# A change to a kernel

A Trainium2 kernel in Tile for eight cores. Each change is traced through the code before it is run; then its result is given, and at the end why.

## The inputs

From the reference program:

~~~python
D_MODEL = 1024
BATCH = 1
SEQ = 1024
DEPTH = 2
EXPAND = 2
D_INNER = EXPAND * D_MODEL
N_HEADS = 8
HEAD_QK = D_MODEL // N_HEADS
HEAD_V = D_INNER // N_HEADS
QK_W = N_HEADS * HEAD_QK
CONV_K = 4
CHUNK = 64
NORM_EPS = 1e-6
N_MIXERS = 2
N_GDN = (DEPTH + 1) // 2
N_MLSTM = DEPTH // 2
GDN_IN = 2 * QK_W + 2 * D_INNER + 2 * N_HEADS
MLSTM_IN = 2 * QK_W + 3 * D_INNER + 2 * N_HEADS
kernel_name = 'hybrid_gdn_mlstm_interleaved'
_drawn_inputs = setup_float32
def setup_float32(seed: int = 0) -> dict:
    key = jax.random.key(0)
    ks = jax.random.split(key, 16)
    nrm = jax.random.normal
    x = nrm(ks[0], (BATCH, SEQ, D_MODEL), jnp.float32)
    norm_w = 1.0 + 0.02 * nrm(ks[1], (DEPTH, D_MODEL), jnp.float32)
    final_norm_w = 1.0 + 0.02 * nrm(ks[2], (D_MODEL,), jnp.float32)
    gdn_w_in = nrm(ks[3], (N_GDN, D_MODEL, GDN_IN), jnp.float32) * D_MODEL ** -0.5
    gdn_conv_w = nrm(ks[4], (N_GDN, CONV_K, 2 * QK_W + D_INNER), jnp.float32) * CONV_K ** -0.5
    gdn_a_log = jnp.log(jax.random.uniform(ks[5], (N_GDN, N_HEADS), jnp.float32, 1.0, 16.0))
    dt = jnp.exp(jax.random.uniform(ks[6], (N_GDN, N_HEADS), jnp.float32, jnp.log(1e-3), jnp.log(1e-1)))
    gdn_dt_bias = dt + jnp.log(-jnp.expm1(-dt))
    gdn_norm_w = 1.0 + 0.02 * nrm(ks[7], (N_GDN, HEAD_V), jnp.float32)
    gdn_w_out = nrm(ks[8], (N_GDN, D_INNER, D_MODEL), jnp.float32) * D_INNER ** -0.5
    mlstm_w_in = nrm(ks[9], (N_MLSTM, D_MODEL, MLSTM_IN), jnp.float32) * D_MODEL ** -0.5
    mlstm_conv_w = nrm(ks[10], (N_MLSTM, CONV_K, 2 * QK_W), jnp.float32) * CONV_K ** -0.5
    mlstm_i_bias = 0.1 * nrm(ks[11], (N_MLSTM, N_HEADS), jnp.float32)
    mlstm_f_bias = jnp.linspace(3.0, 6.0, N_HEADS, dtype=jnp.float32)[None, :] + 0.1 * nrm(ks[12], (N_MLSTM, N_HEADS), jnp.float32)
    mlstm_norm_w = 1.0 + 0.02 * nrm(ks[13], (N_MLSTM, HEAD_V), jnp.float32)
    mlstm_w_out = nrm(ks[14], (N_MLSTM, D_INNER, D_MODEL), jnp.float32) * D_INNER ** -0.5
    return {'x': x, 'norm_w': norm_w, 'final_norm_w': final_norm_w,
            'gdn_w_in': gdn_w_in, 'gdn_conv_w': gdn_conv_w, 'gdn_a_log': gdn_a_log, 'gdn_dt_bias': gdn_dt_bias,
            'gdn_norm_w': gdn_norm_w, 'gdn_w_out': gdn_w_out,
            'mlstm_w_in': mlstm_w_in, 'mlstm_conv_w': mlstm_conv_w, 'mlstm_i_bias': mlstm_i_bias,
            'mlstm_f_bias': mlstm_f_bias, 'mlstm_norm_w': mlstm_norm_w, 'mlstm_w_out': mlstm_w_out}
def setup_float32(seed=0):
    import zlib
    import numpy as np
    out = dict(_drawn_inputs(seed))
    spreads = {}
    factors = {'final_norm_w': 7.719, 'gdn_norm_w': 5.015, 'mlstm_i_bias': 64.0, 'mlstm_norm_w': 33.368}
    for name, (base, spread) in spreads.items():
        noise = np.random.default_rng([zlib.crc32(name.encode()), seed]).standard_normal(out[name].shape)
        drawn = base * np.exp(spread * noise) if base else spread * noise
        out[name] = __import__('jax').numpy.asarray(drawn.astype(out[name].dtype))
    for name, factor in factors.items():
        out[name] = (out[name] * factor).astype(out[name].dtype)
    return out
def setup_inputs():
    return {k: jnp.asarray(v).astype(jnp.bfloat16) for k, v in setup_float32(0).items()}
~~~

## The kernel

This version passes the check below. Parts that the changes do not touch are left out, as marked.

~~~python
from concourse import mybir
import concourse.bass as bass
import numpy as np
import ml_dtypes
BF = mybir.dt.bfloat16
F32 = mybir.dt.float32
I32 = mybir.dt.int32
ACT = mybir.ActivationFunctionType
OP = mybir.AluOpType
LV = [1, 2, 4, 8, 16, 32, 64]
EPS = 1e-6
QS = 128.0 ** -0.5
LN2 = 0.6931471805599453
def input_shard_spec():
    return {}
def _consts():
    ident = np.eye(128, dtype=np.float32)
    masks = np.zeros((128, 7, 64), np.float32)
    i = np.arange(128)
    for l, b in enumerate(LV):
        c = np.arange(64)
        masks[:, l, :] = ((i[:, None] // (2 * b)) == (c[None, :] // b)) & (((i[:, None] // b) % 2) == 1)
    cb = np.concatenate([ident, masks.reshape(128, 448)], 1).astype(ml_dtypes.bfloat16)
    U = np.triu(np.ones((128, 128), np.float32))
    PS = (i[:, None] % 64 == i[None, :] % 64).astype(np.float32)
    PS4 = (i[:, None] % 32 == i[None, :] % 32).astype(np.float32)
    cf = np.concatenate([ident, U, PS, PS4], 1).astype(np.float32)
    return cb, cf
def kernel(tc, ins, outs):
    nc = tc.nc
    G = [list(range(8))]
    V, S, P, T = nc.vector, nc.scalar, nc.gpsimd, nc.tensor
# ... lines 33 to 36 left out
    with tc.sbuf_pool(name="k", bufs=1) as kp, tc.sbuf_pool(name="w", bufs=2) as wp, \
            tc.psum_pool(name="ps", bufs=1) as pp_, \
            tc.block(schedule_with_timeline_sim=True):
        def pj(shape=(128, 512), dt=F32, name="pj"):
            return pp_.tile(list(shape), dt, name=name, tag="pj", bufs=2)
        def pjo(c, shape):
            return pj(shape) if c % 2 == 1 else pp_.tile(list(shape), F32, name="pjo", tag="o")
        def mm(shape, dt=F32, name="mm"):
            return pp_.tile(list(shape), dt, name=name, tag="mm", bufs=1)
        def iv(shape, dt=F32, name="iv"):
            return pp_.tile(list(shape), dt, name=name, tag="iv", bufs=2)
        def ob(shape, dt=F32, name="ob"):
            return pp_.tile(list(shape), dt, name=name, tag="ob", bufs=1)
        def act(out, in_, f, bias=0.0, scale=1.0, accum_out=None):
            return S.activation(out=out, in_=in_, func=f, bias=bias, scale=scale, accum_out=accum_out)
        x = ins["x"]
        xth = [kp.tile([128, 4, 1024], BF, name=f"xt{h}", tag="xt", bufs=1) for h in range(2)]
# ... lines 54 to 56 left out
        w1qkv = kp.tile([128, 8, 512], BF, name="w1qkv", tag="w1qkv")
        w1z = kp.tile([128, 8, 256], BF, name="w1z")
        w1g = kp.tile([128, 8, 2], BF, name="w1g")
        w2z = kp.tile([128, 8, 258], BF, name="w2z")
        w2qk = kp.tile([128, 8, 256], BF, name="w2qk")
        wo1 = [kp.tile([128, 4, 1024], BF, name=f"wo1{i}", tag="wo", bufs=4) for i in range(4)]
        cb = kp.tile([128, 576], BF, name="cb")
        cf = kp.tile([128, 512], F32, name="cf")
        rowsA = kp.tile([16, 128], BF, name="rowsA")
        nwb = kp.tile([128, 2, 256], BF, name="nwb")
        rowsB = kp.tile([24, 128], BF, name="rowsB")
        grow = kp.tile([1, 4], BF, name="grow")
        frow = kp.tile([128, 512], BF, name="frow")
        frow4 = kp.tile([128, 256], BF, name="frow4")
        xr = [kp.tile([128, 512], BF, name=f"xr{h}") for h in range(2)]
        D = nc.sync.dma_start
# ... lines 73 to 75 left out
        P.dma_start(out=rowsA[0:16, :], in_=ins["norm_w"].rearrange("l (k p) -> (l k) p", p=128))
# ... lines 77 to 80 left out
        def qk_cols(w, m):
            return w.rearrange("p k (a m i) -> p k a m i", a=2, m=2)[:, :, :, m, :]
# ... lines 83 to 92 left out
        D(out=rowsB[8:16, :], in_=cw1[:, bass.ds(pid * 256 + 2048, 256)].rearrange("t (m c) -> m t c", m=2))
        for m in range(2):
            D(out=rowsB[16:24, 64 * m:64 * m + 64],
              in_=cw2[:, bass.ds(pid * 128 + m * 1024, 128)].rearrange("t (a i) -> a t i", a=2))
        D(out=w1qkv[:, :, 256:512], in_=w1d[:, :, bass.ds(pid * 256 + 2048, 256)])
        D(out=nwb[:, 0, :], in_=ins["gdn_norm_w"][0].partition_broadcast(128))
        D(out=nwb[:, 1, :], in_=ins["mlstm_norm_w"][0].partition_broadcast(128))
        D(out=w1z[:], in_=w1d[:, :, bass.ds(pid * 256 + 4096, 256)])
        for c in range(4, 8):
            D(out=xt[c], in_=x[0, c * 128:(c + 1) * 128, :])
        for ch in range(2):
            D(out=xr[0][64 * ch:64 * ch + 64, :],
              in_=x[0, :, ch * 512:(ch + 1) * 512][bass.ds(pid * 64, 64), :])
        for ch in range(4):
            for q in range(2):
                D(out=xr[1][32 * ch:32 * ch + 32, q * 256:(q + 1) * 256],
                  in_=x[0, :, ch * 256:(ch + 1) * 256][bass.ds(pid * 32 + (512 + q * 256), 32), :])
        wod1 = ins["gdn_w_out"][0].rearrange("(k p) n -> p k n", p=128)
        wod2 = ins["mlstm_w_out"][0].rearrange("(k p) n -> p k n", p=128)
        for kk in range(4):
            D(out=wo1[kk][:], in_=wod1[:, 4 * kk:4 * kk + 4, :])
        for m in range(2):
            for a in range(2):
                D(out=qk_cols(w2qk[:], m)[:, :, a, :], in_=w2d[:, :, bass.ds(pid * 128 + (m * 1024 + a * 64), 64)])
        D(out=w2z[:, :, 0:256], in_=w2d[:, :, bass.ds(pid * 256 + 6144, 256)])
        with nc.allow_non_contiguous_dma(reason="gate columns"):
            D(out=w2z[:, :, 256:257], in_=w2d[:, :, bass.ds(pid + 8192, 1)], allow_slow_non_contiguous=True)
            D(out=w2z[:, :, 257:258], in_=w2d[:, :, bass.ds(pid + 8200, 1)], allow_slow_non_contiguous=True)
        fw = ins["final_norm_w"]
        for ch in range(2):
            D(out=frow[64 * ch:64 * ch + 64, :],
              in_=fw[ch * 512:(ch + 1) * 512].partition_broadcast(64))
        for ch in range(4):
            D(out=frow4[32 * ch:32 * ch + 32, :],
              in_=fw[ch * 256:(ch + 1) * 256].partition_broadcast(32))
        ident = cb[:, 0:128]
        masks = cb[:, 128:576]
        identf = cf[:, 0:128]
        U = cf[:, 128:256]
        PS = cf[:, 256:384]
        PS4 = cf[:, 384:512]
        ones = kp.tile([128, 1], BF, name="ones")
        onesf = kp.tile([128, 128], F32, name="onesf")
        lnc = kp.tile([128, 1], F32, name="lnc")
        V.memset(ones[:], 1.0)
        V.memset(onesf[:], 1.0)
        V.memset(lnc[:], float(np.log(0.25 * QS)))
        epsc = kp.tile([128, 1], F32, name="epsc")
        V.memset(epsc[:], EPS)
        Xb = []
        for l in range(7):
            t = kp.tile([128, 512], BF, name=f"Xb{l}")
            P.tensor_copy(out=t[:].rearrange("p (c i) -> p c i", c=4), in_=ident.unsqueeze(1).broadcast_to([128, 4, 128]))
            Xb.append(t)
        Sg = kp.tile([128, 5, 256], BF, name="Sg")
        V.memset(Sg[:, 0, :], 0.0)
        Sm = kp.tile([128, 3, 257], BF, name="Sm")
        P.memset(Sm[:, 0, :], 0.0)
        vaug = [kp.tile([128, 4, 257], BF, name=f"vaug{h}") for h in range(2)]
        for h in range(2):
            P.memset(vaug[h][:, :, 256:257], 1.0)
        mcar = kp.tile([1, 1], F32, name="mcar")
        V.memset(mcar[:], 0.0)
        uid = [0]
        def sm(n, dt=F32):
            uid[0] += 1
            return kp.tile([128, n], dt, name=f"sm{uid[0]}")
        def tt(out, a, b, op, e=None):
            (e or V).tensor_tensor(out=out, in0=a, in1=b, op=op)
        def ts(out, a, s1, s2, o0, o1, e=None):
            (e or V).tensor_scalar(out=out, in0=a, scalar1=s1, scalar2=s2, op0=o0, op1=o1)
        def stt(out, a, s, b, o0, o1, accum_out=None):
            V.scalar_tensor_tensor(out=out, in0=a, scalar=s, in1=b, op0=o0, op1=o1, accum_out=accum_out)
        def seed(y, xin):
            V.tensor_scalar(out=y.bitcast(I32), in0=xin.bitcast(I32), scalar1=-0.5, scalar2=1597463007.0,
                            op0=OP.mult, op1=OP.add)
        def rsqrt(xin, n, steps=2):
            y, a = sm(n), sm(n)
            seed(y[:], xin)
            for _ in range(steps):
                stt(a[:], y[:], -0.5, y[:], OP.mult, OP.mult)
                tt(a[:], a[:], xin, OP.mult)
                stt(y[:], a[:], 1.5, y[:], OP.add, OP.mult)
            return y[:]
        def s1(tag):
            return wp.tile([128, 1], F32, name=tag, tag=tag, bufs=3)
        def rsqrt1(xin):
            y, xh = s1("ry"), s1("rx")
            seed(y[:], xin)
            V.tensor_scalar(out=xh[:], in0=xin, scalar1=-0.5, scalar2=None, op0=OP.mult)
            for it in range(2):
                a, y2 = s1(f"ra{it}"), s1(f"rb{it}")
                ts(a[:], y[:], xh[:], y[:], OP.mult, OP.mult)
                ts(y2[:], a[:], 1.5, y[:], OP.add, OP.mult)
                y = y2
            return y[:]
        def warm(n, lhsT, rhs, tag):
            pd = pp_.tile([128, 512], F32, name="warm", tag=tag)
            for _ in range(n):
                T.matmul(pd[:, 0:rhs.shape[-1]], lhsT, rhs, start=True, stop=True)
        def log1pexp_negabs(y, n):
            ab, u, l, e, p = sm(n), sm(n), sm(n), sm(n), sm(n)
            stt(ab[:], y, -1.0, y, OP.mult, OP.min)
            act(u[:], ab[:], ACT.Exp)
            ts(l[:], u[:], LN2 - 1.0, 1.0, OP.mult, OP.add)
            tt(l[:], l[:], u[:], OP.mult)
            for _ in range(2):
                act(e[:], l[:], ACT.Exp, scale=-1.0)
                stt(p[:], u[:], 1.0, e[:], OP.add, OP.mult)
                stt(l[:], l[:], -1.0, p[:], OP.add, OP.add)
            return l[:]
        warm(16, Sg[:, 0, 0:128], Sg[:, 0, :], "o")
        colsA = kp.tile([128, 16], F32, name="colsA")
        colsB = kp.tile([128, 24], F32, name="colsB")
        prA = mm([128, 16], BF)
        T.transpose(prA[:], rowsA[:], ident[0:16, 0:16])
        V.tensor_copy(out=colsA[:], in_=prA[:])
        onesrow = kp.tile([1, 128], BF, name="onesrow")
        V.memset(onesrow[:], 1.0)
        P.tensor_scalar(out=nwb[:, 0, :], in0=nwb[:, 0, :], scalar1=0.5, scalar2=0.0, op0=OP.mult, op1=OP.add)
        P.tensor_scalar(out=nwb[:, 1, :], in0=nwb[:, 1, :], scalar1=0.25, scalar2=0.0, op0=OP.mult, op1=OP.add)
        dg = kp.tile([128, 24, 64], BF, name="dg")
        def gate_consts():
            pg = mm([128, 4])
            T.matmul(pg[:], onesrow[:], grow[:], start=True, stop=True)
            V.tensor_copy(out=gb[:], in_=pg[:])
            act(nea[:], gb[:, 0:1], ACT.Exp)
            V.tensor_scalar(out=nea[:], in0=nea[:], scalar1=-1.0, scalar2=None, op0=OP.mult)
        def conv_consts():
            prB = mm([128, 24], BF)
            T.transpose(prB[:], rowsB[:], ident[0:24, 0:24])
            V.tensor_copy(out=colsB[:], in_=prB[:])
            for n in range(24):
                P.tensor_scalar(out=dg[:, n, :], in0=PS[:, 0:64], scalar1=colsB[:, n:n + 1], scalar2=0.0, op0=OP.mult, op1=OP.add)
        gb = kp.tile([128, 4], F32, name="gb")
        nea = kp.tile([128, 1], F32, name="nea")
        W2 = {}
        def load2():
            w2vo = kp.tile([128, 8, 512], BF, name="w2vo")
            W2["vo"] = w2vo
            D(out=w2vo[:, :, 0:256], in_=w2d[:, :, bass.ds(pid * 256 + 2048, 256)])
            D(out=w2vo[:, :, 256:512], in_=w2d[:, :, bass.ds(pid * 256 + 4096, 256)])
        W2["wo"] = [None] * 4
        def load_wo2(kk, tag, bufs, gate=None):
            W2["wo"][kk] = kp.tile([128, 4, 1024], BF, name=f"wo2{kk}", tag=tag, bufs=bufs)
            if gate is None:
                D(out=W2["wo"][kk][:], in_=wod2[:, 4 * kk:4 * kk + 4, :])
            else:
                with tc.issue_after(gate.ins):
                    D(out=W2["wo"][kk][:], in_=wod2[:, 4 * kk:4 * kk + 4, :])
        hT1 = kp.tile([128, 8, 1024], BF, name="hT1")
        rbs, r4s, rhs_ = [], [], []
        def x_stage(hf):
            ssq = sm(4)
            def sumsq(c):
                h = wp.tile([128, 1024], BF, name="hx", tag=("dif", "vT")[c % 2], bufs=1)
                if c == 1 or (c == 3 and hf == 1):
                    stt(h[:], xt[4 * hf + c], 1.0, xt[4 * hf + c], OP.mult, OP.mult, accum_out=ssq[:, c:c + 1])
                else:
                    act(h[:], xt[4 * hf + c], ACT.Square, accum_out=ssq[:, c:c + 1])
            for c in range(3):
                sumsq(c)
            for k2 in range(4):
                ph = (iv if hf == 0 and k2 >= 2 else pj)([128, 2, 512], BF)
                for k1 in range(2):
                    k = 2 * k2 + k1
                    for c in range(4):
                        T.transpose(ph[:, k1, c * 128:(c + 1) * 128], xt[4 * hf + c][:, k * 128:(k + 1) * 128], ident)
                for k1 in range(2):
                    k = 2 * k2 + k1
                    o = hT1[:, k, hf * 512:(hf + 1) * 512]
                    if k1 == 0:
                        ev = S.activation(out=o, in_=ph[:, k1, :], func=ACT.Copy, bias=0.0, scale=colsA[:, k:k + 1])
                    else:
                        V.tensor_scalar(out=o, in0=ph[:, k1, :], scalar1=colsA[:, k:k + 1], scalar2=None, op0=OP.mult)
            with tc.issue_after(ev.ins):
                sumsq(3)
            v = sm(4)
            ts(v[:], ssq[:], 1.0 / 1024, EPS, OP.mult, OP.add)
            r4 = rsqrt(v[:], 4)
            r4s.append(r4)
            rh = sm(4)
            V.tensor_scalar(out=rh[:], in0=r4, scalar1=0.5, scalar2=None, op0=OP.mult)
            rhs_.append(rh)
        def rstd_rows(hf):
            r4 = r4s[hf]
            pr = mm([128, 4, 128])
            for c in range(4):
                T.matmul(pr[:, c, :], r4[:, c:c + 1].to_broadcast([128, 128]), identf, start=True, stop=True)
            rb = wp.tile([128, 512], F32, name="rb", tag="rb", bufs=1)
            S.copy(out=rb[:], in_=pr[:].rearrange("p c i -> p (c i)"))
            rbs.append(rb)
        def conv_silu(pre, m, dgi, outs_):
            pcs = [pj(), pj()]
            for t in range(4):
                for h in range(2):
                    for r in range(2):
                        rs = slice(64 * r, 64 * r + 64)
                        T.matmul(pcs[r][64 * h:64 * h + 64, :], dg[rs, (dgi + h) * 4 + t, :], pre[rs, m + h, t:t + 512],
                                 start=(t == 0), stop=(t == 3), tile_position=(64 * r, 64 * h), skip_group_check=True)
            for r in (1, 0):
                th = wp.tile([128, 512], BF, name="th", tag="th")
                act(th[:], pcs[r][:], ACT.Tanh, scale=0.5)
                stt(outs_[r], th[:], 1.0, pcs[r][:], OP.add, OP.mult)
        pres = [kp.tile([128, n, 515], BF, name=f"pre{i}", tag="pre", bufs=2) for i, n in ((0, 4), (1, 4))]
        def mk_pre(i):
            if i >= 2:
                pres.append(kp.tile([128, 2, 515], BF, name=f"pre{i}", tag="pre", bufs=2))
            if i % 2 == 0:
                P.memset(pres[i][:, :, 0:3], 0.0)
            else:
                V.tensor_copy(out=pres[i][:, :, 0:3], in_=pres[i - 1][:, :, 512:515])
            return pres[i]
        hT2 = [kp.tile([128, 4096], BF, name=f"hT2{h}") for h in range(2)]
        snd = [kp.tile([128, 1024], BF, name=f"snd{h}", tag="snd", bufs=2) for h in range(4)]
        rcv = [kp.tile([128, 1024], BF, name=f"rcv{h}") for h in range(2)] * 2
        h2T = [kp.tile([128, 512], BF, name=f"h2T{h}", tag="h2T", bufs=2) for h in range(2)]
        on = [kp.tile([128, 512], BF, name=f"on{h}", tag="h2T", bufs=2) for h in range(2)]
        og = [hT1[:, 4 * h:4 * h + 4, :].rearrange("p a (b f) -> p (a b) f", b=2) for h in range(2)]
        x1 = [kp.tile([128, 512], F32, name=f"x1{h}") for h in range(2)]
        def gdn(hf, cc):
            hs = slice(hf * 512, hf * 512 + 512)
            qk = wp.tile([128, 2, 512], BF, name="qk", tag="qk")
            vT = wp.tile([128, 2, 512], BF, name="vT", tag="vT", bufs=1)
            def proj1(m):
                pp = pj()
                for k in range(8):
                    T.matmul(pp[:], w1qkv[:, k, m * 128:(m + 1) * 128], hT1[:, k, hs], start=(k == 0), stop=(k == 7))
                tt(pre1[:, m, 3:515], pp[:], rbs[hf][:], OP.mult)
            zs = wp.tile([128, 4, 256], BF, name="zs", tag="zs")
            gt = sm(8)
            gtv = gt[:].rearrange("p (c g) -> p c g", g=2)
            pgt = mm([128, 8])
            for c in range(4):
                for k in range(8):
                    T.matmul(pgt[:, 2 * c:2 * c + 2], hT1[:, k, hf * 512 + c * 128:hf * 512 + (c + 1) * 128], w1g[:, k, :],
                             start=(k == 0), stop=(k == 7))
            tt(gtv, pgt[:].rearrange("p (c g) -> p c g", g=2), r4s[hf].unsqueeze(2).broadcast_to([128, 4, 2]), OP.mult)
            if hf == 0:
                gate_consts()
            rstd_rows(hf)
            if hf == 0:
                conv_consts()
            def zproj():
                for c in range(4):
                    pz = pj([128, 256])
                    for k in range(8):
                        T.matmul(pz[:], hT1[:, k, hf * 512 + c * 128:hf * 512 + (c + 1) * 128], w1z[:, k, :],
                                 start=(k == 0), stop=(k == 7))
                    th = wp.tile([128, 256], BF, name="thz", tag="thz", bufs=1)
                    act(th[:], pz[:], ACT.Tanh, scale=rhs_[hf][:, c:c + 1])
                    stt(zs[:, c, :], th[:], 1.0, pz[:], OP.add, OP.mult)
                    tt(zs[:, c, :], zs[:, c, :], nwb[:, 0, :], OP.mult, P)
            pre1 = mk_pre(hf)
            proj1(1)
            proj1(0)
            y, g, beta = sm(4), sm(4), sm(4)
            V.tensor_scalar(out=y[:], in0=gtv[:, :, 0], scalar1=gb[:, 1:2], scalar2=None, op0=OP.add)
            l = log1pexp_negabs(y[:], 4)
            stt(g[:], y[:], 0.0, l, OP.max, OP.add)
            V.tensor_scalar(out=g[:], in0=g[:], scalar1=nea[:], scalar2=None, op0=OP.mult)
            act(beta[:], gtv[:, :, 1], ACT.Tanh, scale=0.5)
            ts(beta[:], beta[:], 0.5, 0.5, OP.mult, OP.add)
            pgc = mm([128, 8])
            T.matmul(pgc[:, 0:4], U, g[:], start=True, stop=True)
            T.matmul(pgc[:, 4:8], onesf[:], g[:], start=True, stop=True)
            gc = sm(8)
            V.tensor_copy(out=gc[:], in_=pgc[:])
            gtot = gc[:, 4:8]
            ngc, egc, egt, ekd = sm(4), sm(4), sm(4), sm(4)
            V.tensor_scalar(out=ngc[:], in0=gc[:, 0:4], scalar1=-1.0, scalar2=None, op0=OP.mult)
            act(egc[:], gc[:, 0:4], ACT.Exp)
            act(egt[:], gtot, ACT.Exp)
            tt(ekd[:], gtot, gc[:, 0:4], OP.subtract)
            act(ekd[:], ekd[:], ACT.Exp)
            prb = mm([128, 4, 128])
            for c in range(4):
                T.matmul(prb[:, c, :], g[:, c:c + 1].to_broadcast([128, 128]), U, start=True, stop=True)
            egb = wp.tile([128, 512], BF, name="egb", tag="egb", bufs=1)
            act(egb[:], prb[:].rearrange("p c i -> p (c i)"), ACT.Exp)
            E = wp.tile([128, 4, 128], BF, name="E", tag="E", bufs=1)
            dif = wp.tile([128, 4, 128], F32, name="dif", tag="dif", bufs=1)
            for c in range(4):
                V.tensor_scalar(out=dif[:, c, :], in0=prb[:, c, :], scalar1=ngc[:, c:c + 1], scalar2=0.0,
                                op0=OP.add, op1=OP.min)
            act(E[:], dif[:], ACT.Exp)
            P.affine_select(out=E[:], in_=E[:], pattern=[[0, 4], [1, 128]], compare_op=OP.is_ge, fill=0.0,
                            base=0, channel_multiplier=-1)
            conv_silu(pre1, 0, 0, [qk[:, 0, :], qk[:, 1, :]])
            def ssq_cols(m):
                sq = wp.tile([128, 512], BF, name="sq1", tag="sq1", bufs=1)
                act(sq[:], qk[:, m, :], ACT.Square)
                pq = mm([128, 4])
                for c in range(4):
                    T.matmul(pq[:, c:c + 1], sq[:, c * 128:(c + 1) * 128], ones[:], start=True, stop=True)
                v4 = sm(4)
                ts(v4[:], pq[:], 0.25, EPS, OP.mult, OP.add)
                return rsqrt(v4[:], 4)
            rk = sm(4)
            V.tensor_scalar(out=rk[:], in0=ssq_cols(1), scalar1=0.5, scalar2=None, op0=OP.mult)
            Dc, hb, kbc, kdc = sm(4), sm(4), sm(4), sm(4)
            tt(Dc[:], beta[:], rk[:], OP.mult)
            V.tensor_scalar(out=hb[:], in0=beta[:], scalar1=0.5, scalar2=None, op0=OP.mult)
            tt(kbc[:], Dc[:], egc[:], OP.mult)
            tt(kdc[:], rk[:], ekd[:], OP.mult)
            dm = wp.tile([128, 7, 4, 64], BF, name="dm", tag="dm", bufs=1)
            mk = masks.rearrange("p (l c) -> p l c", l=7)
            for c in range(4):
                P.tensor_scalar(out=dm[:, :, c, :], in0=mk, scalar1=Dc[:, c:c + 1], scalar2=-1.0, op0=OP.mult, op1=OP.mult)
            qg = wp.tile([128, 512], BF, name="qg", tag="qg")
            tt(qg[:], qk[:, 0, :], egb[:], OP.mult)
            AB = wp.tile([128, 4, 2, 128], BF, name="AB", tag="AB")
            for c2 in range(2):
                pk = mm([128, 2, 2, 128])
                for c1 in range(2):
                    c = 2 * c2 + c1
                    T.matmul(pk[:, c1, :, :], qk[:, 1, c * 128:(c + 1) * 128], qk[:, :, c * 128:(c + 1) * 128], start=True, stop=True)
                for c1 in range(2):
                    c = 2 * c2 + c1
                    stt(AB[:, c, :, :], pk[:, c1, :, :], rk[:, c:c + 1],
                        E[:, c, :].unsqueeze(1).broadcast_to([128, 2, 128]), OP.mult, OP.mult)
            yield
            Tm = wp.tile([128, 4, 128], BF, name="Tm", tag="Tm", bufs=1)
            Vm = wp.tile([128, 4, 128], BF, name="Vm", tag="Vm")
            idb = ident.unsqueeze(1).broadcast_to([128, 4, 128])
            P.tensor_copy(out=Tm[:], in_=idb)
            P.tensor_copy(out=Vm[:], in_=idb)
            pA = iv([128, 2, 4, 64], name="pA")
            pB = iv([128, 4, 64], name="pB")
            for l, b in enumerate(LV):
                yield
                ev = lambda t: t.rearrange("p c (n two b) -> p c two n b", two=2, b=b)
                fl = lambda t: t.rearrange("p c i -> p (c i)").rearrange("p (m two b) -> p two m b", two=2, b=b)
                ml = lambda t: t.rearrange("p c (n b) -> p (c n) b", b=b)
                for c in range(4):
                    T.matmul(pA[:, 0, c, :], AB[:, c, 1, :], ev(Tm[:])[:, c, 0], start=True, stop=True)
                xe = Xb[l][:].rearrange("p (m two b) -> p two m b", two=2, b=b)
                tt(xe[:, 0], ml(pA[:, 0]), ml(dm[:, l, :, :]), OP.mult)
                if b != 64:
                    xc = Xb[l][:].rearrange("p (c n two b) -> p c two n b", c=4, two=2, b=b)
                    T.matmul(pB[:], ident, fl(Tm[:])[:, 0], start=True, stop=False, skip_group_check=True)
                    for c in range(4):
                        T.matmul(pB[:, c, :], Vm[:, c, :], xc[:, c, 0], start=False, stop=(c == 3), skip_group_check=True)
                for c in range(4):
                    T.matmul(pA[:, 1, c, :], Xb[l][:, c * 128:(c + 1) * 128], ev(Vm[:])[:, c, 1], start=True, stop=True)
                if b != 64:
                    S.copy(out=fl(Tm[:])[:, 0], in_=ml(pB[:]))
                S.copy(out=fl(Vm[:])[:, 1], in_=ml(pA[:, 1]))
            yield
            for m in (2, 3):
                proj1(m)
            conv_silu(pre1, 2, 2, [vT[:, 0, :], vT[:, 1, :]])
            rq = sm(4)
            V.tensor_scalar(out=rq[:], in0=ssq_cols(0), scalar1=0.5 * QS, scalar2=None, op0=OP.mult)
            vk = wp.tile([128, 4, 384], BF, name="vk", tag="vk")
            vb, kb = vk[:, :, 0:256], vk[:, :, 256:384]
            kd = wp.tile([128, 4, 128], BF, name="kd", tag="kd")
            for c2 in range(2):
                pt = mm([128, 2, 3, 128], BF)
                for c1 in range(2):
                    c = 2 * c2 + c1
                    cs = slice(c * 128, (c + 1) * 128)
                    T.transpose(pt[:, c1, 0, :], qk[:, 1, cs], ident)
                    T.transpose(pt[:, c1, 1, :], vT[:, 0, cs], ident)
                    T.transpose(pt[:, c1, 2, :], vT[:, 1, cs], ident)
                for c1 in range(2):
                    c = 2 * c2 + c1
                    act(kb[:, c, :], pt[:, c1, 0, :], ACT.Copy, scale=kbc[:, c:c + 1])
                    V.tensor_scalar(out=kd[:, c, :], in0=pt[:, c1, 0, :], scalar1=kdc[:, c:c + 1], scalar2=None, op0=OP.mult)
                    act(vb[:, c, :].rearrange("p (b a i) -> p a b i", a=2, b=2), pt[:, c1, 1:3, :].rearrange("p a (b i) -> p a b i", b=2),
                        ACT.Copy, scale=hb[:, c:c + 1])
            uw = wp.tile([128, 4, 384], BF, name="uw", tag="uw", bufs=1)
            MT = wp.tile([128, 4, 128], BF, name="MT", tag="MT", bufs=1)
            for c in range(4):
                pu = iv([128, 384])
                T.matmul(pu[:], Vm[:, c, :], vk[:, c, :], start=True, stop=True)
                S.copy(out=uw[:, c, :], in_=pu[:])
            pM = iv([128, 4, 128])
            for c in range(4):
                T.matmul(pM[:, c, :], uw[:, c, 256:384], kd[:, c, :], start=True, stop=True)
            for c in range(4):
                stt(MT[:, c, :], ident, egt[:, c:c + 1], pM[:, c, :], OP.mult, OP.subtract)
            pw = iv([128, 4, 128])
            for c in range(4):
                T.matmul(pw[:, c, :], kb[:, c, :], Vm[:, c, :], start=True, stop=True)
            nwk = wp.tile([128, 4, 128], BF, name="nwk", tag="nwk")
            S.mul(out=nwk[:], in_=pw[:], mul=-1.0)
            zproj()
            yield
            s2, rqr = sm(4), sm(4)
            stt(s2[:], rq[:], 1.0 / 256, rq[:], OP.mult, OP.mult)
            tt(rqr[:], rq[:], r4s[hf], OP.mult)
            for c in range(4):
                gci = 4 * hf + c
                pS = pp_.tile([128, 256], F32, name="pS", tag="ch")
                T.matmul(pS[:], kd[:, c, :], uw[:, c, 0:256], start=True, stop=False)
                T.matmul(pS[:], MT[:, c, :], Sg[:, gci % 5, :], start=False, stop=True)
                S.copy(out=Sg[:, (gci + 1) % 5, :], in_=pS[:])
            ozs, ss4 = [], sm(4)
            for c in range(4):
                yield
                gci = 4 * hf + c
                pw2 = iv([128, 256], name="pw2")
                T.matmul(pw2[:], Vm[:, c, :], vb[:, c, :], start=True, stop=False)
                T.matmul(pw2[:], nwk[:, c, :], Sg[:, gci % 5, :], start=False, stop=True)
                w = wp.tile([128, 256], BF, name="w", tag="w")
                S.copy(out=w[:], in_=pw2[:])
                po = pp_.tile([128, 256], F32, name="po", tag=("o", "ch")[c % 2])
                T.matmul(po[:], qg[:, c * 128:(c + 1) * 128], Sg[:, gci % 5, :], start=True, stop=False)
                T.matmul(po[:], AB[:, c, 0, :], w[:], start=False, stop=True)
                js = wp.tile([128, 256], BF, name="js", tag="js", bufs=1)
                act(js[:], po[:], ACT.Square, accum_out=ss4[:, c:c + 1])
                oz = wp.tile([128, 256], BF, name="oz", tag="oz", bufs=4)
                tt(oz[:], po[:], zs[:, c, :], OP.mult)
                ozs.append(oz)
            tt(ss4[:], ss4[:], s2[:], OP.mult)
            V.tensor_scalar(out=ss4[:], in0=ss4[:], scalar1=EPS, scalar2=None, op0=OP.add)
            sc = sm(4)
            tt(sc[:], rsqrt(ss4[:], 4), rqr[:], OP.mult)
            for c in range(4):
                oz = ozs[c]
                if c % 2:
                    act(oz[:], oz[:], ACT.Copy, scale=sc[:, c:c + 1])
                else:
                    V.tensor_scalar(out=oz[:], in0=oz[:], scalar1=sc[:, c:c + 1], scalar2=None, op0=OP.mult)
            send_chunks(ozs, hf, range(4))
            yield
            exchange(hf)
            yield
        def send_chunk(oz, xi, c):
            send_chunks([oz], xi, [c])
        def send_chunks(ozl, xi, cl):
            pts = ob([128, len(cl), 2, 128], BF)
            for i in range(len(cl)):
                for e in range(2):
                    T.transpose(pts[:, i, e, :], ozl[i][:, e * 128:(e + 1) * 128], ident)
            for i, c in enumerate(cl):
                put_chunk(pts[:, i], xi, c)
        def put_chunk(pt, xi, c):
            cp = S.copy if c % 2 else V.tensor_copy
            if xi % 2 == 0:
                cp(out=snd[xi][:].rearrange("p (r e t) -> p r e t", r=8, e=2)[:, 2 * c:2 * c + 2, :, :],
                   in_=pt.rearrange("p e (s t) -> p s e t", s=2))
            else:
                o = qv(snd[xi], xi)[:, c // 2, 4 * (c % 2):4 * (c % 2) + 4]
                cp(out=o, in_=pt.rearrange("p e (s t) -> p s e t", s=4))
        def qv(t, xi):
            if xi == 1:
                return t[:].rearrange("p (r q e t) -> p q r e t", q=2, r=8, e=2)
            return t[:].rearrange("p (q r e t) -> p q r e t", q=2, r=8, e=2)
        def exchange(xi, q=None):
            if xi < 3:
                o, i_ = rcv[xi][:], snd[xi][:]
            else:
                o, i_ = rcv[xi][:, q * 512:(q + 1) * 512], snd[xi][:, q * 512:(q + 1) * 512]
            sem = cc.sems[xi if not q else 8]
            n = cc.remote_dma_broadcast_einops(o.rearrange("p (r f) -> p r f", r=8), i_.rearrange("p (r f) -> p r f", r=8),
                                               remote_sem=sem, rearrange="R p S f -> S p R f")
            cc.wait_inc(sem, n, acquire=[o])
        def outproj4(q, wo, xi, py):
            rv = qv(rcv[xi], xi)
            for k in range(16):
                for ch in range(4):
                    T.matmul(py[32 * ch:32 * ch + 32, :], rv[:, q, k // 2, k % 2, :],
                             wo[k // 4][:, k % 4, ch * 256:(ch + 1) * 256],
                             start=(k == 0), stop=(k == 15), tile_position=(0, 32 * ch), skip_group_check=True)
        def sumsq4(xo, ss, q, ps):
            js = wp.tile([128, 512], BF, name="js2", tag="h2", bufs=1)
            act(js[:, 0:256], xo, ACT.Square, accum_out=ss[:, q:q + 1])
        def layer1_out1():
# ... lines 563 to 575 left out
            h2 = wp.tile([128, 512], BF, name="h2", tag="h2", bufs=1)
# ... lines 577 to 580 left out
            for q in range(2):
                for j in range(2):
                    T.transpose(pt[:, q, j, :, :].rearrange("p a t -> p (a t)"),
                                h2[:, q * 256 + j * 128:q * 256 + (j + 1) * 128], ident)
            mine = h2T[1][:].rearrange("p (q t a j) -> p q j a t", q=2, t=32, a=4)
            wcol = colsA[:, 8:16].rearrange("p (a j) -> p j a", j=2)
# ... lines 587 to 593 left out
        def layer2_out1(q):
            py = (mm if q == 0 else ob)([128, 256])
            outproj4(q, W2["wo"], 3, py[:])
            if q == 0:
                x2s.append(wp.tile([128, 2, 256], F32, name="rb", tag="rb", bufs=1))
# ... lines 599 to 605 left out
            with tc.issue_after(tail[0].ins):
                act(rr[:], pp[:], ACT.Sqrt, bias=epsc[:], scale=1.0 / 1024)
            V.reciprocal(out=rr[:], in_=rr[:])
            o = on[1][:, q * 256:(q + 1) * 256]
# ... lines 610 to 618 left out
        def outproj(hf, wo, xi, resid, cc):
            py = ob([128, 512])
            for k in range(16):
                for ch in range(2):
                    last = T.matmul(py[64 * ch:64 * ch + 64, :], rcv[xi][:].rearrange("p (r e t) -> p r e t", r=8, e=2)[:, k // 2, k % 2, :],
                             wo[k // 4][:, k % 4, ch * 512:(ch + 1) * 512],
                             start=(k == 0), stop=(k == 15), tile_position=(0, 64 * ch), skip_group_check=True)
            xo = x1[hf]
            tt(xo[:], py[:], resid, OP.add)
            ss = sm(1)
            js = wp.tile([128, 512], BF, name="js2", tag="h2", bufs=1)
# ... lines 630 to 632 left out
            if tail:
                rr = s1("ry")
                with tc.issue_after(tail[0].ins):
                    act(rr[:], pp[:], ACT.Sqrt, bias=epsc[:], scale=1.0 / 1024)
                V.reciprocal(out=rr[:], in_=rr[:])
                return xo, rr[:], last
# ... lines 639 to 641 left out
        def gather_h(hf, xo, r, cc):
            h2 = wp.tile([128, 512], BF, name="h2", tag="h2", bufs=1)
            V.tensor_scalar(out=h2[:], in0=xo[:], scalar1=r, scalar2=None, op0=OP.mult)
            pt = ob([128, 4, 2, 64], BF)
            for j in range(4):
                T.transpose(pt[:, j, :, :].rearrange("p a b -> p (a b)"), h2[:, j * 128:(j + 1) * 128], ident)
            mine = h2T[hf][:].rearrange("p (t a j) -> p a j t", a=2, j=4)
            for ch in range(2):
                tt(mine[:, ch], pt[:, :, ch, :], colsA[:, 8 + 4 * ch:12 + 4 * ch].unsqueeze(2).broadcast_to([128, 4, 64]), OP.mult)
            n = cc.remote_dma_broadcast_einops(hT2[hf][:].rearrange("p (r f) -> p r f", r=8), h2T[hf][:],
                                               remote_sem=cc.sems[4 + hf], repeat="R p f -> S p R f")
            cc.wait_inc(cc.sems[4 + hf], n, acquire=[hT2[hf][:]])
        def mlstm(hf, cc):
            hT = hT2[hf][:].rearrange("p (t k) -> p t k", k=8)
            qk = wp.tile([128, 2, 512], BF, name="qk", tag="qk")
            va = vaug[hf]
            gate = wp.tile([128, 4, 256], BF, name="gate", tag="zs")
# ... lines 659 to 669 left out
            l = log1pexp_negabs(y[:], 4)
            stt(lf[:], y[:], 0.0, l, OP.min, OP.subtract)
            pb = mm([128, 4])
            T.matmul(pb[:], U, lf[:], start=True, stop=False)
            pfx = sm(5)
            if hf == 0:
# ... lines 676 to 681 left out
            lfc.append(pfx)
            T.matmul(pb[:], onesf[:], pfx[:, 0:4], start=False, stop=True)
            B, a, alnc = sm(4), sm(4), sm(4)
            V.tensor_copy(out=B[:], in_=pb[:])
# ... lines 686 to 689 left out
            rm = wp.tile([4, 128], F32, name="rm", tag="rm", bufs=1)
            ar = wp.tile([4, 128], F32, name="ar", tag="ar", bufs=1)
# ... lines 692 to 695 left out
            me = kp.tile([1, 5], F32, name=f"me{hf}")
# ... lines 697 to 709 left out
            tt(t4[:], mprev, mend, OP.subtract)
            act(wst[:], t4[:], ACT.Exp)
            tt(wkey[:], alnc[:], mend, OP.subtract)
            act(wkey[:], wkey[:], ACT.Exp)
            tt(emt[:], mb[:, 8:12], mprev, OP.max)
            tt(emt[:], emt[:], B[:], OP.add)
            act(emt[:], emt[:], ACT.Exp, scale=-1.0)
            prb = mm([128, 4, 128])
            for c in range(4):
                T.matmul(prb[:, c, :], identf[0:4, c:c + 1].to_broadcast([4, 128]), rm[:], start=True, stop=True)
            Mb = wp.tile([128, 4, 128], F32, name="dif", tag="dif", bufs=1)
            for c in range(4):
                V.tensor_scalar(out=Mb[:, c, :], in0=prb[:, c, :], scalar1=mprev[:, c:c + 1], scalar2=None, op0=OP.max)
            Pm = wp.tile([128, 4, 128], BF, name="E", tag="E", bufs=1)
            inter = wp.tile([128, 4, 128], BF, name="egb", tag="egb", bufs=1)
            for c in range(4):
                act(Pm[:, c, :], Mb[:, c, :], ACT.Exp, scale=-1.0, bias=alnc[:, c:c + 1])
                act(inter[:, c, :], Mb[:, c, :], ACT.Exp, scale=-1.0, bias=mprev[:, c:c + 1])
            P.affine_select(out=Pm[:], in_=Pm[:], pattern=[[0, 4], [1, 128]], compare_op=OP.is_ge, fill=0.0,
                            base=0, channel_multiplier=-1)
            for c in range(4):
                pz = pj([128, 256])
                for k in range(8):
                    T.matmul(pz[:], hT[:, c * 128:(c + 1) * 128, k], w2z[:, k, 0:256], start=(k == 0), stop=(k == 7))
                th = wp.tile([128, 256], BF, name="thz", tag="thz", bufs=1)
# ... lines 735 to 739 left out
            for m in range(2):
# ... lines 741 to 745 left out
                else:
                    S.copy(out=pre2[:, m, 3:515], in_=pp[:])
            conv_silu(pre2, 0, 4, [qk[:, 0, :], qk[:, 1, :]])
            qi = wp.tile([128, 512], BF, name="qg", tag="qg")
            tt(qi[:], qk[:, 0, :], inter[:].rearrange("p c i -> p (c i)"), OP.mult)
            pk = mm([128, 4, 128])
            for c in range(4):
                cs = slice(c * 128, (c + 1) * 128)
                T.matmul(pk[:, c, :], qk[:, 1, cs], qk[:, 0, cs], start=True, stop=True)
            AT = wp.tile([128, 4, 128], BF, name="AT", tag="nwk")
            tt(AT[:], pk[:], Pm[:], OP.mult)
            pt = mm([128, 4, 128], BF)
            for c in range(4):
                T.transpose(pt[:, c, :], qk[:, 1, c * 128:(c + 1) * 128], ident)
            kw = wp.tile([128, 4, 128], BF, name="kw", tag="MT", bufs=1)
            for c in range(4):
# ... lines 762 to 766 left out
            for c in range(4):
# ... lines 768 to 773 left out
                th = wp.tile([128, 256], BF, name="thz", tag="thz", bufs=1)
# ... lines 775 to 781 left out
                if gci < 7:
                    pS = pp_.tile([128, 257], F32, name="pS2", tag="ch")
                    T.matmul(pS[:], kw[:, c, :], va[:, c, :], start=True, stop=True)
                    stt(Sm[:, (gci + 1) % 3, :], Sm[:, gci % 3, :], wst[:, c:c + 1], pS[:], OP.mult, OP.add)
                po = iv([128, 257], name="po2")
                T.matmul(po[:], qi[:, c * 128:(c + 1) * 128], Sm[:, gci % 3, :], start=True, stop=False)
                T.matmul(po[:], AT[:, c, :], va[:, c, :], start=False, stop=True)
                js, ss, v = wp.tile([128, 256], BF, name="js", tag="js", bufs=1), s1("ss"), s1("sv")
                aq, den = s1("aq"), s1("den")
                act(aq[:], po[:, 256:257], ACT.Abs)
                act(js[:], po[:, 0:256], ACT.Square, accum_out=ss[:])
                ts(den[:], aq[:], emt[:, c:c + 1], 1e18, OP.max, OP.min)
                stt(v[:], den[:], EPS, den[:], OP.mult, OP.mult)
                oz = wp.tile([128, 256], BF, name="oz", tag="oz", bufs=4)
# ... lines 796 to 810 left out
            for c, oz, ss, v in late:
                rr = s1("ry")
                with tc.issue_after(tail[0].ins):
                    act(rr[:], ss[:], ACT.Sqrt, bias=v[:], scale=1.0 / 256)
                V.reciprocal(out=rr[:], in_=rr[:])
                V.tensor_scalar(out=oz[:], in0=oz[:], scalar1=rr[:], scalar2=None, op0=OP.mult)
# ... lines 817 to 826 left out
        with tc.collective(replica_groups=G, shared_outs=[t[:] for t in rcv[:2]] + [t[:] for t in hT2] + [hT1[:]],
                           sems=10) as cc:
            def adv(g, n=1):
                for _ in range(n):
                    next(g)
            def finish(hf, xo, r):
                stt(on[hf][:], xo[:], r, frow[:], OP.mult, OP.mult)
                n = cc.remote_dma_broadcast_einops(og[hf], on[hf][:], remote_sem=cc.sems[6 + hf],
                                                   repeat="R p f -> S p R f")
                cc.wait_inc(cc.sems[6 + hf], n, acquire=[og[hf]])
                for ch in range(2):
                    nc.sync.dma_start(
                        out=outs[0][0, hf * 512:(hf + 1) * 512, ch * 512:(ch + 1) * 512].rearrange("(r t) n -> t r n", t=64),
                        in_=og[hf][64 * ch:64 * ch + 64])
# ... lines 841 to 856 left out
            scr = kp.tile([1, 8], BF, name="scr")
# ... lines 858 to 869 left out
~~~

## The check

Each version is built for the chip and then run in the instruction-level simulator with its race detector on. The run must end, and the outputs must be finite and agree with the reference within bounds. A version can fail by a data race, a semaphore race, a deadlock, NaN or inf, wrong values, a read of memory that it has not written, or a refusal by the build. The simulator fills memory that was never written with NaN and refuses most reads of bytes that still belong to an earlier tile. Tile gives a tile its slot at its first write; tiles of one tag take their slots in the order in which the code first writes them, while other ready work may be reordered; a deadlock over slots is found when the kernel is built.

## Change 1, to the kernel above

~~~diff
--- before.py
+++ after.py
@@ -212,6 +212,10 @@
         P.tensor_scalar(out=nwb[:, 0, :], in0=nwb[:, 0, :], scalar1=0.5, scalar2=0.0, op0=OP.mult, op1=OP.add)
         P.tensor_scalar(out=nwb[:, 1, :], in0=nwb[:, 1, :], scalar1=0.25, scalar2=0.0, op0=OP.mult, op1=OP.add)
         dg = kp.tile([128, 24, 64], BF, name="dg")
+        mneg = kp.tile([128, 128], BF, name="mneg")
+        P.memset(mneg[:], -1e30)
+        P.affine_select(out=mneg[:], in_=mneg[:], pattern=[[1, 128]], compare_op=OP.is_gt, fill=0.0,
+                        base=0, channel_multiplier=-1)
         def gate_consts():
             pg = mm([128, 4])
             T.matmul(pg[:], onesrow[:], grow[:], start=True, stop=True)
@@ -367,17 +371,14 @@
             act(ekd[:], ekd[:], ACT.Exp)
             prb = mm([128, 4, 128])
             for c in range(4):
-                T.matmul(prb[:, c, :], g[:, c:c + 1].to_broadcast([128, 128]), U, start=True, stop=True)
+                T.matmul(prb[:, c, :], g[:, c:c + 1].to_broadcast([128, 128]), U, start=True, stop=True, skip_group_check=True)
             egb = wp.tile([128, 512], BF, name="egb", tag="egb", bufs=1)
             act(egb[:], prb[:].rearrange("p c i -> p (c i)"), ACT.Exp)
             E = wp.tile([128, 4, 128], BF, name="E", tag="E", bufs=1)
-            dif = wp.tile([128, 4, 128], F32, name="dif", tag="dif", bufs=1)
-            for c in range(4):
-                V.tensor_scalar(out=dif[:, c, :], in0=prb[:, c, :], scalar1=ngc[:, c:c + 1], scalar2=0.0,
-                                op0=OP.add, op1=OP.min)
-            act(E[:], dif[:], ACT.Exp)
-            P.affine_select(out=E[:], in_=E[:], pattern=[[0, 4], [1, 128]], compare_op=OP.is_ge, fill=0.0,
-                            base=0, channel_multiplier=-1)
+            for c in range(4):
+                T.matmul(prb[:, c, :], mneg[:], ident, start=False, stop=True, skip_group_check=True)
+            for c in range(4):
+                act(E[:, c, :], prb[:, c, :], ACT.Exp, bias=ngc[:, c:c + 1])
             conv_silu(pre1, 0, 0, [qk[:, 0, :], qk[:, 1, :]])
             def ssq_cols(m):
                 sq = wp.tile([128, 512], BF, name="sq1", tag="sq1", bufs=1)
~~~

### Trace

**Step 1. The diff, hunk by hunk.**
- Constants: a new `mneg`, [128,128] BF in pool `kp`, 256 bytes per partition. It is filled by `P.memset` and then cut by `P.affine_select`.
- `prb` matmuls: they gain `skip_group_check=True`. Destination is one `mm` tile, [128,4,128] F32, 4*128*4 = 2048 bytes, one bank.
- `dif` allocation, four `V.tensor_scalar` clamps, one Exp and one `P.affine_select` over `E`: removed from `gdn`.
- Four new matmuls write `prb[:, c, :]` with `lhsT=mneg`, `rhs=ident`, `start=False`.
- Four new activations write `E[:, c, :]` from `prb[:, c, :]` with `bias=ngc[:, c:c + 1]`.

**Step 2. Is the mask the right way round?** The select value is `0 - p + i`, kept where it is > 0. So `mneg[p,i]` is -1e30 for i > p and 0 elsewhere, diagonal included. The matmul gives `mneg.T @ ident`, so output [p,i] is `mneg[i,p]`: -1e30 for p > i. The removed select kept `i - p >= 0` and zeroed p > i. The two masks are the same set, diagonal kept in both. -1e30 fits BF, and each sum has one nonzero term at most, since `ident` is `cb[:, 0:128]`.

**Step 3. Operands and first writers.** `mneg` is written whole by the memset before the select, and both sit before the `gdn` body in code order; Tile carries the read-after-write to TensorE. GpSimd touches only SBUF here. Both matmul operands are BF in SBUF, and the output is F32 in PSUM with 128 columns. The bias `ngc[:, c:c+1]` is [128,1] F32, written by VectorE before. All are legal.

**Step 4. Does removing `dif` break the tag?** `hx` (tag "dif" for c even), and `Mb` with [128,4,128] F32 in `mlstm`, still use it. The size maximum stays 2048 bytes and bufs=1 simply has one user fewer. Every byte of `E` is written by the four activations, c = 0..3, 128 columns each. The GpSimd wait on `E` goes away with its instruction. Nothing is left unordered.

**Step 5. Overlap between the read by `egb` and the new writes.** `act(egb[:], prb...)` reads the entire bank on ScalarE, then TensorE rewrites it. Both name the same tile, so the write-after-read becomes a semaphore wait, and `E`'s activations wait for the matmuls. `egb` therefore still sees the pure cumulative sums, and there is no bank conflict.

**Step 6. What do the `start=False` matmuls add to?** The Trainium skill's PSUM page states that a matmul with the first flag clears the written bits of the whole 2 KiB bank in each quadrant it touches, not only of its own columns; a matmul without it adds where the bit is set and overwrites where it is clear. Run the first loop, M = 128, so all four quadrants:
- c=0, `start=True`: bits of columns 0..511 cleared, 0..127 set.
- c=1: all cleared, including 0..127; 128..255 set.
- c=2: all cleared; 256..383 set.
- c=3: all cleared; 384..511 set.

The data of all four blocks survives, which is why the old reads were right. The bits survive for block 3 only.

**Step 7. The second loop.**
- c=0, `start=False`: bits of 0..127 are clear, so the product overwrites. `prb[:, 0, :]` becomes 0 or -1e30, and the cumulative sum gc[i] is gone.
- c=1 and c=2: the same, by columns 128..255 and 256..383.
- c=3: bits set, so it adds, correctly.

Could the ScalarE read in between restore the bits? No; only TensorE changes them. Could a different order of the four starts save it? Any order leaves just the last one's bits. `skip_group_check=True` on both loops removes the group check as an objection, but does not change the bits. Contrast `pB`: a single start matmul covers all its columns before the `start=False` ones, so its bits are set everywhere.

**Step 8. Size of the damage.** For chunks 0..2 of each half, `E[p,i]` for i >= p is exp(0 - gc[p]) rather than exp(gc[i] - gc[p]). gc is a cumulative sum of negative g, so this exponent is positive and grows with p, and the old `min 0` clamp has been removed. g = -A * softplus(y + dt_bias), with A from 1 to 16 and dt from 1e-3 to 0.1. With y's unit-scale projection the mean softplus is about 1.6 dt, so over 128 tokens |gc| reaches roughly 210 * A * dt. A head with A*dt = 0.1 reaches about 21, exp = 1e9; one with A*dt above 0.42 passes 88, where F32 exp is inf.

**Step 9. Does it stay finite in moderate heads?** `AB[:, c, 1, :]` takes `E` as a factor and feeds the triangular inverse over `LV`. True entries are below 1; these are of order 0.1 * exp(|gc[p]|). Inverse entries contain products along chains of up to 127 positions. With total decay G, the log of such a product is about 64 G - 300, which passes 88 near G = 6, or A*dt near 0.03. Among eight heads at least one such head is very likely. Overflow gives inf in `Tm`, `Vm` or `Xb`. The next matmuls multiply it by the zeros of the triangle or mask, and inf * 0 is NaN. `uw`, `Sg` and `oz` carry it into `send_chunks` and `exchange`, and the output projection sums all heads, so one bad core spoils every core's rows.

**Step 10. Remaining places.** The eight `mm` uses around `prb` keep their order with bufs=1; no new tile of that tag is requested. `mneg` adds 256 bytes; growth is small. Block 3's `E` without the clamp could exceed 1 only by rounding.

**Step 11. Weighing.** Masks, orders, tags and operand types hold. The fault is certain on every schedule: three of the four mask matmuls overwrite instead of adding. The remaining doubt is only its form: wrong finite values if every head decays weakly, otherwise overflow and NaN. The drawn decays make non-finite values the expected first sign, in the first `gdn` half.

Verdict before the run: it produces NaN or inf (chance of passing: 3 in 100).

### Result

The version produced NaN or inf.

~~~text
concourse.bass_interp.WorkerFailure: Worker process crashed during simulation: 1 (exit code 1), 2 (exit code 1), 3 (exit code 1), 4 (exit code 1), 5 (exit code 1), 6 (exit code 1), 7 (exit code 1)
Worker 1 raised bass_rust.NonfiniteError: dt.float32@mm_469_set:[[512, 128], [1, 128]]_acted has 1128 nonfinite elements, 6.884765625%
(The other workers' errors are in this exception's `raised`, and on stderr.)
~~~

## Trying a fix

Steps 6 to 8 hold. Worker 1's 1128 nonfinite elements of 128 by 128 equal 1+...+47: the kept triangle from row 81, where exp(-gc[p]) overflows. The sums in `prb` must keep their written bits; one clearing start in the first loop supplies that.

~~~diff
--- before.py
+++ after.py
@@ -372,5 +372,5 @@
             prb = mm([128, 4, 128])
             for c in range(4):
-                T.matmul(prb[:, c, :], g[:, c:c + 1].to_broadcast([128, 128]), U, start=True, stop=True, skip_group_check=True)
+                T.matmul(prb[:, c, :], g[:, c:c + 1].to_broadcast([128, 128]), U, start=(c == 0), stop=True, skip_group_check=True)
             egb = wp.tile([128, 512], BF, name="egb", tag="egb", bufs=1)
             act(egb[:], prb[:].rearrange("p c i -> p (c i)"), ACT.Exp)
~~~

Block 0 clears the bank's bits. Blocks 1 to 3 then overwrite clear columns and set them, so all four mask products add. `egb` still reads pure sums, and masked entries become exp(-1e30) = 0. The remaining risk is order: block 0's write must stay first of the four on TensorE. No tile or space changes; rounding on the unclamped diagonal is small. Chance of passing: 88 in 100.

The patched version passed the check.

The run confirms that one clearing start lets all four mask products add; the patched version was not run on a chip. The patch cures the fault and gives up nothing of the change: `mneg`, the second accumulation and the removal of `dif` stay. It relies on block 0 being first in TensorE's queue. No other printed place shows the slip.

## Why change 1 failed

The Trainium skill's PSUM page gives the deciding rule: a first-flag matmul clears the written bits of the whole bank in its quadrants, and a later matmul without the flag overwrites where the bit is clear. Before the change nothing accumulated into `prb`, and clearing bits leaves the data in place. On a chip there is real harm: the page measured this clearing on trn2, where it raises no error, so three blocks would lose their sums there too.

The trace in hindsight. Steps 6 and 7 decided it. Step 8 names the right overflow, exp(0 - gc[p]).

Steps 8 and 9 estimated the decays instead of computing them. The result settles that doubt: on worker 1 the Exp itself overflows, so the chain through `Tm`, `Vm` and `Xb` was not needed. The patched version passes without the old clamp, as step 10's remark on rounding allows. No second fault showed.

To carry over. When a matmul with `start=False` is added after several `start=True` matmuls in one PSUM bank and the same quadrants, track the written bits through each start: only the columns of the last one accumulate, and the others are overwritten.
